# A change to a kernel

A Trainium2 kernel in raw Bass. Each change is traced through the code before it is run; then its result is given, and at the end why.

## The inputs

From the reference program:

~~~python
D_MODEL = 1024
BATCH = 1
SEQ = 2048
DEPTH = 1
DEC_BATCH = 8
DEC_SEQ = 1
PAST_LEN = 4096
PAGE_SIZE = 128
HEAD_DIM = D_MODEL // 8
HEADS_PER_GROUP = 4
ATTN_PATTERNS = ((128, 1), (512, 4), (2048, 16))
N_ATTN_GROUPS = len(ATTN_PATTERNS)
QKV_WIDTH = N_ATTN_GROUPS * HEADS_PER_GROUP * HEAD_DIM
ATTN_WIDTH = HEADS_PER_GROUP * HEAD_DIM
POOL_WINDOWS = (2, 4, 8, 16)
N_POOL_GROUPS = len(POOL_WINDOWS)
POOL_GROUP_DIM = D_MODEL // 8
POOL_WIDTH = N_POOL_GROUPS * POOL_GROUP_DIM
POOL_STATE = max(POOL_WINDOWS) - 1
Q_BLOCK = 128
IN_WIDTH = 3 * QKV_WIDTH + ATTN_WIDTH + 2 * POOL_WIDTH + 2 * D_MODEL
EPS = 1e-6
kernel_name = 'dilated_attn_pool_gated_hybrid_step'
_drawn_inputs = setup_inputs
def setup_inputs(seed: int = 0) -> dict:
    key = jax.random.key(seed)
    ks = jax.random.split(key, 24)
    f32 = jnp.float32
    nrm = lambda k, shape, s: jax.random.normal(k, shape, f32) * s
    kv_shape = lambda w: (DEPTH, DEC_BATCH, min(w, PAST_LEN), 2, HEADS_PER_GROUP, HEAD_DIM)
    return {
        'x_prompt': nrm(ks[0], (BATCH, SEQ, D_MODEL), 1.0),
        'x_sample': nrm(ks[1], (DEC_BATCH, DEC_SEQ, D_MODEL), 1.0),
        'state_kv_w128': nrm(ks[2], kv_shape(ATTN_PATTERNS[0][0]), 1.0),
        'state_kv_w512': nrm(ks[3], kv_shape(ATTN_PATTERNS[1][0]), 1.0),
        'state_kv_w2048': nrm(ks[4], kv_shape(ATTN_PATTERNS[2][0]), 1.0),
        'state_pool': nrm(ks[5], (DEPTH, DEC_BATCH, POOL_STATE, POOL_WIDTH), 1.0),
        'c_prompt': nrm(ks[6], (BATCH, D_MODEL), 1.0),
        'c_sample': nrm(ks[7], (DEC_BATCH, D_MODEL), 1.0),
        'norm_g': 1.0 + nrm(ks[8], (DEPTH, D_MODEL), 0.02),
        'w_ada': nrm(ks[9], (DEPTH, D_MODEL, 3 * D_MODEL), D_MODEL ** -0.5),
        'b_ada': nrm(ks[10], (DEPTH, 3 * D_MODEL), 0.02),
        'w_in': nrm(ks[11], (DEPTH, D_MODEL, IN_WIDTH), D_MODEL ** -0.5),
        'q_gain': 1.0 + nrm(ks[12], (DEPTH, N_ATTN_GROUPS, HEAD_DIM), 0.02),
        'k_gain': 1.0 + nrm(ks[13], (DEPTH, N_ATTN_GROUPS, HEAD_DIM), 0.02),
        'w_pool': nrm(ks[14], (DEPTH, N_POOL_GROUPS, POOL_GROUP_DIM, POOL_GROUP_DIM), POOL_GROUP_DIM ** -0.5),
        'b_pool': nrm(ks[15], (DEPTH, N_POOL_GROUPS, POOL_GROUP_DIM), 0.02),
        'pool_scale': 1.0 + nrm(ks[16], (DEPTH, POOL_WIDTH), 0.02),
        'w_a_out': nrm(ks[17], (DEPTH, ATTN_WIDTH, D_MODEL), ATTN_WIDTH ** -0.5),
        'w_b_out': nrm(ks[18], (DEPTH, POOL_WIDTH, D_MODEL), POOL_WIDTH ** -0.5),
        'w_out': nrm(ks[19], (DEPTH, D_MODEL, D_MODEL), D_MODEL ** -0.5),
    }
def setup_inputs(seed=0):
    import zlib
    import numpy as np
    out = dict(_drawn_inputs(seed))
    spreads = {}
    factors = {'norm_g': 3.421, 'q_gain': 8.0, 'k_gain': 4.5, 'b_pool': 8.0, 'pool_scale': 8.0}
    for name, (base, spread) in spreads.items():
        noise = np.random.default_rng([zlib.crc32(name.encode()), seed]).standard_normal(out[name].shape)
        drawn = base * np.exp(spread * noise) if base else spread * noise
        out[name] = __import__('jax').numpy.asarray(drawn.astype(out[name].dtype))
    for name, factor in factors.items():
        out[name] = (out[name] * factor).astype(out[name].dtype)
    return out
~~~

## The kernel

This version passes the check below. Parts that the changes do not touch are left out, as marked.

~~~python
from contextlib import ExitStack
import concourse.bass as bass
from concourse import mybir
F32 = mybir.dt.float32
F32R = mybir.dt.float32r
ALU = mybir.AluOpType
ACT = mybir.ActivationFunctionType
AX = mybir.AxisListType
P = 128
D = 1024
KT = D // P
SEQ = 2048
NS = 8
TT = SEQ + NS
HEADS, GROUPS, E = 4, 3, 128
PATTERNS = ((128, 1), (512, 4), (2048, 16))
BLOCKS = SEQ // P
CH = 512
NCH = SEQ // CH
NBC = 5
BCH = -(-TT // NBC)
CQ, CK, CV, CZA, CU, CZB, CGA = 0, 1536, 3072, 4608, 5120, 5632, 6144
POOLS = (2, 4, 8, 16)
PADU = 16
NPS = 15
EPS = 1e-6
MASKED = -1e30
LEAD = 16
LEAD_DMA = 16
# ... lines 30 to 41 left out
def build(nc, x_prompt, x_sample, state_kv_w128, state_kv_w512, state_kv_w2048, state_pool, c_prompt, c_sample,
# ... lines 43 to 50 left out
    w_in_v = w_in[0].rearrange("(k p) c -> p k c", p=P)
    o_dram = nc.dram_tensor("o_dram", [SEQ, NO, OW], F32, kind="Internal").ap()
    bT_dram = nc.dram_tensor("bT_dram", [4, P, TT], F32, kind="Internal").ap()
    gT_dram = nc.dram_tensor("gT_dram", [20, P, TT], F32, kind="Internal").ap()
    qkv_dram = nc.dram_tensor("qkv_dram", [NO, SEQ, 3 * E], F32, kind="Internal").ap()
    samp_dram = nc.dram_tensor("samp_dram", [NS, 3, NO, E], F32, kind="Internal").ap()
    gate_dram = nc.dram_tensor("gate_dram", [1 + NS, D], F32, kind="Internal").ap()
# ... lines 58 to 65 left out
    with whole:
        def scope(stack):
            def sb(name, shape, dt=F32, side=None):
                return stack.enter_context(nc.sbuf_tensor(name, shape, dt, side=side))
            def ps(name, shape, dt=F32):
                return stack.enter_context(nc.psum_tensor(name, shape, dt))
            def sem(name):
                one = nc.alloc_semaphore(name=name)
                if stack is not whole:
                    phase_sems.append(one)
                return one
            return sb, ps, sem
        keep_sb, _, keep_sem = scope(whole)
# ... lines 79 to 83 left out
        late = keep_sem("late")
        big = ExitStack()
        whole.enter_context(big)
        big_sb, _, _ = scope(big)
        with ExitStack() as before_h:
            early = scope(before_h)[0]("early", [P, 2 * KT, TT])
# ... lines 90 to 96 stand in the diff
def finish(nc, scope, v):
    hH, hL, ident, vecT, aTs = (v[n] for n in ("hH", "hL", "ident", "vecT", "aTs"))
# ... lines 99 to 106 stand in the diff
    with both, stack:
        both_sb, _, _ = scope(both)
        cH = both_sb("m_wH", [P, KT, TT], F32R)
        with ExitStack() as same_place:
            c_raw = scope(same_place)[0]("m_raw", [P, KT, TT])
# ... lines 112 to 132 stand in the diff
            pool_sb, _, _ = scope(pooling)
            uT = pool_sb("uT", [P, PADU + TT], side="right")
            run = [pool_sb(f"run{i}", [P, PADU + SEQ], side="right") for i in range(2)]
            mixed = pool_sb("mixed", [P, TT], side="right")
            zS = pool_sb("zS", [P, TT], side="right")
        ol, cw = combine_tiles(both_sb)
        kt = [sb(f"kt{g}", [P, HE]) for g in range(GROUPS)]
# ... lines 140 to 155 stand in the diff
        pp = [ps(f"pp{i}", [P, 512]) for i in range(NBC)]
        ppool = [ps(f"ppool{i}", [P, 512]) for i in range(2)]
        psA = ps("d_psA", [P, 512])
        w_landed = [sem(f"wb_landed{i}") for i in range(2)]
        w_hi, w_lo, proj_done, evac = (sem(n) for n in ("w_hi", "w_lo", "proj_done", "evac"))
        out_stored = [sem(f"out_stored{i}") for i in range(NBC)]
# ... lines 162 to 171 left out
        q_landed = [sem(f"q_landed{g}") for g in range(GROUPS)]
        v_landed = [[sem(f"v_landed{i}_{g}") for g in range(GROUPS)] for i in range(2)]
        def cols_of(c):
            return slice(c * BCH, min((c + 1) * BCH, TT))
        def width(c):
            return cols_of(c).stop - cols_of(c).start
# ... lines 178 to 186 stand in the diff
            return strided(rows, 0, P, d)
        stack.close()
        m = combine(nc, scope, {**v, "wH": cH, "wL": cL, "w_raw": c_raw, "ol": ol, "cw": cw})
        LAST = 2 * NBC
        SPILLED = END0 - 2 * PAIRS
        with nc.Block() as block:
            @block.sync
            def _(sp):
# ... lines 195 to 201 stand in the diff
                        sp.wait_ge(gated, m + 1)
                        sp.dma_start(bT_dram[p, :, cols_of(c)], gst[m % 2][:, 0:width(c)]).then_inc(b_stored[m % 2], 16)
                def keys(b):
                    for g in range(GROUPS):
                        sp.wait_ge(scored, after(b * GROUPS + (g - GROUPS)))
# ... lines 207 to 237 left out
                sp.dma_start(snew_dram.rearrange("b h g -> b (h g)"), snew[:, :, :].rearrange("b h g -> b (h g)")).then_inc(snew_out, 16)
                sp.wait_ge(snew_out, 16)
                sp.dma_start(scn[:, :], snew_dram.rearrange("b h g -> (b h) g")).then_inc(snew_in, 16)
                sp.wait_ge(tail_ready, 2)
                sp.dma_start(pool_p, urow[:, :]).then_inc(late, 16)
                sp.dma_start(pool_s[:, NPS - 1, :], usrow[:, :]).then_inc(late, 16)
# ... lines 244 to 255 stand in the diff
                sp.wait_ge(pn_out, 16)
                sp.dma_start(pn[:, :], pnew_dram.rearrange("b h g -> b (h g)")).then_inc(pn_in, 16)
                with sp.Fori(0, 2) as i:
# ... lines 259 to 263 left out
                load(END0, 0, gate_column(END0))
                load(END0 + 1, 1, gate_column(END0 + 1))
# ... lines 266 to 276 stand in the diff
                    for c in range(NBC - 1):
                        sp.wait_ge(proj_done, after(END0 * NBC + 2 * c + 1))
                        load_weights(c)
                    sp.wait_ge(proj_done, after(END0 * NBC + LAST - 1))
                    for i in range(NBC):
                        sp.wait_ge(out_stored[i], LEAD_DMA + 16 * (SPILLED + 2))
# ... lines 283 to 288 left out
            def _(pool):
                nc.gpsimd.memset(uT[:, 0:PADU], 0.0).then_inc(pad_ready, 1)
                for t in range(PADU):
                    nc.gpsimd.memset(recip[:, t:t + 1], 1.0 / (t + 1)).then_inc(pad_ready, 1)
                nc.gpsimd.memset(pick[:, :], 0.0).then_inc(pick_ready, 1)
                pool.wait_ge(pick_ready, 1)
                nc.gpsimd.memset(pick[:, NS - 1:NS], 1.0).then_inc(pick_ready, 1)
                def split_hi(n, slot, landed):
# ... lines 297 to 317 stand in the diff
                    steps[0] += 1
# ... lines 319 to 363 left out
                def weigh(b, i):
                    for g in range(GROUPS):
                        dve.wait_ge(v_landed[i][g], (b - i) * 8 + 16)
                        rows = vt[i][g][:, :].rearrange("p (h e) -> p h e", e=E)
                        scaled = nc.vector.tensor_tensor(rows, rows, pT[:, g, b * HEADS:(b + 1) * HEADS].unsqueeze(2).to_broadcast([P, HEADS, E]),
                                                         ALU.mult)
# ... lines 370 to 377 stand in the diff
                dve.wait_ge(pad_ready, 1 + PADU)
                for p in range(PAIRS):
# ... lines 380 to 388 left out
                nc.vector.tensor_copy(urow[:, :], ppool[0][0:NPS, :]).then_inc(tail_ready, 1)
# ... lines 390 to 392 left out
                nc.vector.tensor_reduce(snew[:, :, :].rearrange("b h g -> b g h"), q_new[:, :, :].rearrange("b (g h) e -> b g h e", h=HEADS),
# ... lines 394 to 403 stand in the diff
                nc.vector.tensor_reduce(st[:, 0:1], scr[:, :], AX.X, ALU.max)
                chained(nc.vector.tensor_reduce(st[:, 1:2], scn[:, :], AX.X, ALU.max))
                chained(nc.vector.tensor_tensor(st[:, 5:6], st[:, 0:1], st[:, 1:2], ALU.max))
                nc.vector.tensor_scalar(st[:, 2:3], st[:, 5:6], -1.0, None, ALU.mult).then_inc(max_ready, 1)
# ... lines 408 to 448 left out
            def _(act):
# ... lines 450 to 457 stand in the diff
                for p in range(PAIRS):
                    if p:
                        act.wait_ge(mix_ready, p)
                    for c in range(NBC):
                        chunk(2 * p, c, uT[:, PADU + c * BCH:PADU + c * BCH + width(c)], ACT.Copy)
                    if p:
# ... lines 464 to 485 stand in the diff
                    act.wait_ge(out_stored[i], LEAD_DMA + 16 * (SPILLED + q // NBC))
# ... lines 487 to 493 stand in the diff
                def end(weights_hi, pooling_hi, attention_hi):
# ... lines 495 to 509 left out
            def _(pe):
                pe.sem_inc(proj_done, LEAD)
                pe.sem_inc(pv_used, LEAD)
                def project(n, slot):
                    pe.wait_ge(w_lo, after(n))
                    for c in range(NBC):
                        pe.wait_ge(evac, after(n * NBC + (c - NBC)))
                        three_pass(nc, pp[c][:, 0:width(c)], [(wH[slot][:, k, :], wL[slot][:, k, :], hH[:, k, cols_of(c)], hL[:, k, cols_of(c)])
                                                              for k in range(KT)]).then_inc(proj_done, 1)
# ... lines 519 to 549 left out
                pe.wait_ge(tail_saved, PAIRS)
                pe.wait_ge(biased, NBC * PAIRS)
                for g in range(4):
# ... lines 553 to 560 stand in the diff
                pe.wait_ge(scored, after(NS * GROUPS - 1))
                pe.wait_ge(tail_ready, 2)
                for g in range(GROUPS):
# ... lines 564 to 582 left out
                def end(transposes):
                    for q in range(LAST):
                        last(q)
                        if q == 3:
                            pe.wait_ge(a_rows, 1)
                            for h in range(HEADS):
                                done = nc.tensor.transpose(ppool[0][:, h * NS:(h + 1) * NS], a_new[:, h * E:(h + 1) * E], ident[0:NS, 0:NS])
                            done.then_inc(aT_done, 1)
                        if q in (5, 7):
# ... lines 592 to 600 stand in the diff
    m, l = o[:, :, E + 1:E + 2].rearrange("p n o -> p (n o)"), o[:, :, E:E + 1].rearrange("p n o -> p (n o)")
    by_head = lambda ap: ap.rearrange("p (g h) -> p h g", h=HEADS)
    as_groups = lambda ap: ap.rearrange("p (g h) -> p g h", h=HEADS)
    over = lambda ap: ap.unsqueeze(1).to_broadcast([P, GROUPS, HEADS])
    row = lambda k: cw[:, k, :]
# ... lines 606 to 617 left out
def three_pass(nc, out, terms, before=None):
    last = None
    for i, (sH, sL, mH, mL) in enumerate(terms):
        if before:
            before(i)
        nc.tensor.matmul(out, sH, mH, start=(i == 0), stop=False)
        nc.tensor.matmul(out, sH, mL, start=False, stop=False)
        last = nc.tensor.matmul(out, sL, mH, start=False, stop=(i == len(terms) - 1))
    return last
def shifted_copy(eng, v, g, b, done, piece=0, pieces=1):
# ... lines 628 to 631 left out
    def flat(a):
# ... lines 633 to 636 left out
def attend(nc, scope, v):
    hH, hL, hs, ident = v["hH"], v["hL"], v["hs"], v["ident"]
# ... lines 639 to 643 left out
    w_in_v, o_dram, samp_dram, bulk, qkv_dram = v["w_in_v"], v["o_dram"], v["samp_dram"], v["bulk"], v["qkv_dram"]
    SAMP = BLOCKS
    units = [(g, h) for g in (2, 1, 0) for h in range(HEADS)]
    UNITS = len(units)
    UNIT = BLOCKS + 1
    STEPS = UNITS * UNIT
# ... lines 650 to 655 stand in the diff
        return (r + d * P * n + d * (P - 1)) // P
# ... lines 657 to 679 left out
    SAMP_T, GATE_AT, GATE_OUT, SPLIT_AT, FIRST_SPLIT_AT = 0, (3, 4), 5, 4, 12
# ... lines 681 to 687 stand in the diff
    def hi_by(n):
# ... lines 689 to 691 left out
    def written(n):
# ... lines 693 to 698 stand in the diff
        wst, wL, wH = [], [], []
        for i in range(2):
            with ExitStack() as same_place:
                wst.append(scope(same_place)[0](f"a_wst{i}", [P, KT, 3, P]))
            if i == 1:
                with ExitStack() as same_place:
                    first_sb, _, _ = scope(same_place)
                    x_first = first_sb("x_first", [P, XC, D])
# ... lines 707 to 712 stand in the diff
            first_sb, _, _ = scope(same_place)
# ... lines 714 to 717 left out
        with ExitStack() as same_place:
            first_sb, _, _ = scope(same_place)
# ... lines 720 to 735 left out
        with ExitStack() as same_place:
            first_sb, _, _ = scope(same_place)
# ... lines 738 to 741 left out
        pp = [ps(f"a_pp{i}", [P, 512]) for i in range(2)]
# ... lines 743 to 776 left out
        h_hi = {who: sem(f"h_hi_{who}") for who in ("act", "dve")}
# ... lines 778 to 784 stand in the diff
        t_done, t_evac, s_done, s_masked, max_neg, exp_done, pt_done, pt_evac, pv_done, o_evac = (
# ... lines 786 to 788 left out
        landed = [sem(f"qkv_landed{i}") for i in range(RIN)]
# ... lines 790 to 808 stand in the diff
                    g, h = units[u]
                    slot = n % RS
                    sp.wait_ge(qk_normed, n + 1)
                    sp.wait_ge(act_read, n + 1)
                    if b < BLOCKS:
                        sp.dma_start(qkv_dram[u, b * P:(b + 1) * P, :], qkv[:, slot, :, :].rearrange("p i e -> p (i e)")).then_inc(rows_written[slot], 16)
# ... lines 815 to 820 left out
                def load_block(j):
                    u, b = attention[j]
                    g = units[u][0]
                    r, d, n, _ = block_tokens(g, b)
# ... lines 825 to 853 left out
                for s in range(ALL):
                    u, b = divmod(s, UNIT)
                    if s == GATE_OUT + 2:
# ... lines 857 to 864 stand in the diff
                        load_block(at_slot[s + AHEAD])
                    piece, at = divmod(s, PACE)
# ... lines 867 to 876 stand in the diff
                    sp.wait_ge(kv_stored[i], 16 * kept(n))
            @block.gpsimd
            def _(pool):
# ... lines 880 to 890 left out
                def make_mask():
# ... lines 892 to 896 left out
                                            base=0, pattern=[[1, P]], channel_multiplier=-1).then_inc(mask_step, 1)
# ... lines 898 to 906 stand in the diff
                    nc.gpsimd.tensor_tensor(rs[0:rows, s % 2, :], ms[0:rows, s % 2, :], mhalf[0:rows, :], ALU.pow).then_inc(powered, 1)
# ... lines 908 to 915 left out
                for s in range(STEPS):
# ... lines 917 to 919 left out
                    if s == SAMP_T + 1:
                        pool.wait_ge(samp_step, 2)
                        nc.gpsimd.tensor_copy(hs[:, :, 0:NS], hs_t[:, :, :])
                        nc.gpsimd.tensor_copy(hH[:, :, SEQ:TT], hs_t[:, :, :]).then_inc(samp_hi, 1)
                    for u, k in splits_at(s):
# ... lines 925 to 930 stand in the diff
                act.dma_start(rows[24:32, :], v["norm_g"][0].rearrange("(a b) -> a b", b=P)).then_inc(rows_in, 16)
                act.wait_ge(c_landed, 32)
                nc.scalar.activation(c_sig, c_in, ACT.Sigmoid).then_inc(c_sigm, 1)
# ... lines 934 to 1003 left out
                def output(j):
                    u, b = attention[j]
                    g, h = units[u]
                    r, d, n, _ = block_tokens(g, b)
                    act.wait_ge(pv_done, j + 1)
# ... lines 1009 to 1014 stand in the diff
# ... lines 1015 to 1020 left out
                    if s - 1 in at_slot:
# ... lines 1022 to 1027 stand in the diff
            def _(dve):
                def x_means(ts):
                    for t in ts:
                        dve.wait_ge(x_squared, t + 1)
                        nc.vector.tensor_scalar(x_ms[:, t:t + 1], x_ss[:, t:t + 1], 1.0 / D, EPS, ALU.mult, ALU.add).then_inc(x_mean, 1)
# ... lines 1033 to 1036 left out
                def split_h(n):
                    tc, k = divmod(n, KT)
                    cols = slice(tc * CH, (tc + 1) * CH)
# ... lines 1040 to 1042 left out
                    if hi_by(n) == "dve":
                        nc.vector.tensor_copy(hH[:, k, cols], hst[n % SR][:, :]).then_inc(h_hi["dve"], 1)
                    dve.wait_ge(h_hi[hi_by(n)], hi_count(n))
                    nc.vector.tensor_tensor(hL[:, k, cols], hst[n % SR][:, :], hH[:, k, cols].bitcast(F32), ALU.subtract).then_inc(h_lo, 1)
                def gate_out(j):
# ... lines 1048 to 1056 stand in the diff
                        dve.wait_ge(low_read, s // UNIT + 1)
                        nc.vector.tensor_tensor(s_sum[:, :], pp[s % 2][0:NS, 0:3 * P], s_low[:, :], ALU.add).then_inc(samp_summed, 1)
# ... lines 1059 to 1120 left out
                for s in range(ALL + DRAIN):
# ... lines 1122 to 1142 left out
                    if s == SAMP_T + 2:
                        dve.wait_ge(samp_hi, 1)
                        nc.vector.tensor_tensor(hL[:, :, SEQ:TT], hs_t[:, :, :], hH[:, :, SEQ:TT].bitcast(F32), ALU.subtract)
                        nc.vector.tensor_tensor(hs[:, :, LOW:], hs_t[:, :, :], hH[:, :, SEQ:TT].bitcast(F32), ALU.subtract).then_inc(samp_lo, 1)
                    if s == GATE_OUT:
                        dve.wait_ge(bg_landed, 16 * CG)
                        dve.wait_ge(w_ada_used, 2 * KT)
                        for j in range(CG):
# ... lines 1151 to 1156 stand in the diff
                    u, b = divmod(s, UNIT)
                    if s >= 2:
                        pe.wait_ge(act_read, s - 1)
                        pe.wait_ge(qk_normed, s - 1)
                    if s == SAMP:
                        pe.wait_ge(samp_lo, 1)
                    if b == SAMP:
                        for k in range(KT):
                            nc.tensor.matmul(pp[s % 2][0:LOW + NS, 0:3 * P], hs[:, k, :], wH[u % 2][:, k, :], start=(k == 0), stop=False)
                            last = nc.tensor.matmul(pp[s % 2][0:LOW + NS, 0:3 * P], hs[:, k, :], wL[u % 2][:, k, :], start=False, stop=(k == KT - 1))
                        last.then_inc(proj_done, 1)
                        return
                    cols = slice(b * P, (b + 1) * P)
                    def split(k):
                        if s < NX and s % XC == 0:
                            pe.wait_ge(h_lo, s // XC * KT + k + 1)
                        if b == 0:
# ... lines 1174 to 1179 stand in the diff
                        pe.wait_ge(t_evac, j)
# ... lines 1181 to 1204 left out
                def row(k, out, weights, n, cols):
# ... lines 1206 to 1243 left out
                    x_transposes(n)
# ... lines 1245 to 1250 stand in the diff
                        pe.wait_ge(xs_normed, 1)
# ... lines 1252 to 1267 left out
                    if s - 2 in at_slot:
# ... lines 1269 to 1275 stand in the diff
    wH, wL, w_raw, ol, cw = (v[n] for n in ("wH", "wL", "w_raw", "ol", "cw"))
    o_dram, bT_dram, gT_dram, gate_dram = v["o_dram"], v["bT_dram"], v["gT_dram"], v["gate_dram"]
    xp, yp, xs, ys = v["xp"], v["yp"], v["xs"], v["ys"]
    NT, CW = 2, 2 * P
    CS = CW + NS
    NC = SEQ // CW
    RG, RA = 4, 4
# ... lines 1283 to 1302 stand in the diff
        pT = ps("c_pT", [P, 512])
# ... lines 1304 to 1327 left out
        def sync(sp, end):
# ... lines 1329 to 1348 left out
            def load_weights(n):
                cols = pieces[n]
# ... lines 1351 to 1389 left out
        def scalar(act, end):
# ... lines 1391 to 1402 left out
            def body(c, last, first=False):
                cols = CS if last else CW
# ... lines 1405 to 1429 left out
        def vector(dve, end):
# ... lines 1431 to 1443 left out
            def gate_a(c, i):
# ... lines 1445 to 1449 left out
                cols = slice(i * P, (i + 1) * P)
# ... lines 1451 to 1461 left out
            def branch(c, f, last):
                n = c * KT + f
                cols = CS if last else CW
# ... lines 1465 to 1581 left out
def kernel(**inputs):
# ... lines 1583 to 1588 left out
    for name in _INS:
        a = _np.ascontiguousarray(inputs[name])
        arrays[f"in_{name}_dram"] = a
        args.append(nc.dram_tensor(f"in_{name}_dram", a.shape, _mybir.dt.from_np(a.dtype), kind="ExternalInput").ap())
    for i, shape in enumerate(_OUTS):
        args.append(nc.dram_tensor(f"out_{i}_dram", shape, F32, kind="ExternalOutput").ap())
# ... lines 1595 to 1597 left out
~~~

## The check

Each version is built for the chip and then run in the instruction-level simulator with its race detector on. The run must end, and the outputs must be finite and agree with the reference within bounds. A version can fail by a data race, a semaphore race, a deadlock, NaN or inf, wrong values, a read of memory that it has not written, or a refusal by the build. The simulator fills memory that was never written with NaN and refuses most reads of bytes that still belong to an earlier tile.

## Change 1, to the kernel above

~~~diff
--- before.py
+++ after.py
@@ -90,7 +90,7 @@
         hH = big_sb("hH", [P, KT, TT], F32R)
         hL = big_sb("hL", [P, KT, TT], F32R)
         hs = big_sb("hs", [P, KT, LOW + NS], F32R)
-        w_first = attend(nc, scope, locals())
+        first_tiles = attend(nc, scope, locals())
         end_phase()
         big.close()
         finish(nc, scope, locals())
@@ -99,8 +99,8 @@
     w_in_v, bT_dram, gT_dram, bulk, late = (v[n] for n in ("w_in_v", "bT_dram", "gT_dram", "bulk", "late"))
     o_dram, samp_dram, snew_dram, pnew_dram, states = (v[n] for n in ("o_dram", "samp_dram", "snew_dram", "pnew_dram", "states"))
     pool_p, pool_s, state_pool = v["pool_p"][0, 0], v["pool_s"][0], v["state_pool"][0]
-    PAIRS, NF = 4, 28
-    SCORE0, SOFT0, VALUE0, END0 = 12, 20, 22, 26
+    PAIRS, NF = 4, 26
+    SCORE0, SOFT0, VALUE0, END0 = 10, 18, 20, 24
     BH = NS * HEADS
     HE = HEADS * E
     both, stack = ExitStack(), ExitStack()
@@ -112,21 +112,26 @@
         cL = both_sb("m_wL", [P, KT, TT], F32R)
         sb, ps, sem = scope(stack)
         sb("hs_place", [P, KT, LOW + NS])
-        sb("wst", [P, 2, KT, P])
-        wst = branch_staging(v["w_first"])
-        wH = [sb(f"wH{i}", [P, KT, P], F32R) for i in range(2)]
-        wL = [sb(f"wL{i}", [P, KT, P], F32R) for i in range(2)]
         gst = [sb(f"gst{i}", [P, BCH]) for i in range(2)]
         pst = [sb(f"pst{i}", [P, BCH]) for i in range(2)]
         ost = [sb(f"ost{i}", [P, BCH]) for i in range(NBC)]
         wpool = sb("wpool", [P, 4, P])
-        recip = sb("recip", [P, PADU])
-        pick = sb("pick", [P, 2 * NS - 1])
         sp_rows = sb("sp_rows", [NS * NPS, 4 * P])
         spT = sb("spT", [P, 4, NS * NPS])
+        urow = sb("urow", [NPS, 4 * P])
         s_sum = sb("s_sum", [P, 2, NS])
         utail = sb("utail", [P, 4, NPS + NS])
-        urow = sb("urow", [NPS, 4 * P])
+        recip = sb("recip", [P, PADU])
+        pick = sb("pick", [P, 2 * NS])
+        sc = sb("sc", [P, GROUPS, BH])
+        pT = sb("pT", [P, GROUPS, BH])
+        snew = sb("snew", [NS, HEADS, GROUPS])
+        scn = sb("scn", [BH, GROUPS])
+        st = sb("st", [BH, 8])
+        pcn = sb("pcn", [BH, GROUPS])
+        sb("pad", [P, 8])
+        sb("tiles_place", [P, 6, KT, P])
+        wst, wH, wL = ([w[:, i, :, :] for i in range(2)] for w in v["first_tiles"])
         usrow = sb("usrow", [NS, 4 * P])
         pooling = ExitStack()
         with pooling:
@@ -140,16 +145,10 @@
         qb = [sb(f"qb{g}", [P, HE]) for g in range(GROUPS)]
         vt = (kt, qb)
         prod = sb("prod", [P, HE])
-        sc = sb("sc", [P, GROUPS, BH])
         q_new = sb("q_new", [NS, NO, E])
         kv_new = sb("kv_new", [NS, NO, E])
-        snew = sb("snew", [NS, HEADS, GROUPS])
         scr = sb("scr", [BH, GROUPS * P])
-        scn = sb("scn", [BH, GROUPS])
-        st = sb("st", [BH, 8])
         pcr = sb("pcr", [BH, GROUPS * P])
-        pcn = sb("pcn", [BH, GROUPS])
-        pT = sb("pT", [P, GROUPS, BH])
         pn = sb("pn", [NS, NO])
         a_new = q_new[:, :, :].rearrange("b n e -> b (n e)")[:, 0:HE]
         zs = sb("zs", [P, 4, NS])
@@ -178,9 +177,9 @@
         def column(n):
             if n < 2 * PAIRS:
                 return (CU, CZB)[n % 2] + n // 2 * P
-            return CZA + (n - 2 * PAIRS) * P if n < 2 * PAIRS + 4 else gate_column(n)
+            return CZA + (n - 2 * PAIRS) * P if n < SCORE0 else gate_column(n)
         def gate_column(n):
-            return n * P + (CGA - (2 * PAIRS + 4) * P)
+            return n * P + (CGA - SCORE0 * P)
         def carried(g, b, which):
             W, d = PATTERNS[g]
             rows = states[g][0, bass.ds(b, 1), :, which, :, :].rearrange("o w h e -> (o w) (h e)")
@@ -195,7 +194,7 @@
                 def load(n, slot, col):
                     sp.wait_ge(w_lo, after(n - 2))
                     apart(sp, v["passed"])
-                    sp.dma_start(wst[slot][:, :, :], w_in_v[:, :, bass.ds(col, P)]).then_inc(w_landed[slot], 16)
+                    sp.dma_start(wst[slot], w_in_v[:, :, bass.ds(col, P)]).then_inc(w_landed[slot], 16)
                 def store_b(p):
                     for c in range(NBC):
                         m = p * NBC + c
@@ -244,12 +243,10 @@
                 with sp.Fori(0, NS // 2) as i:
                     n = i * 2 + SCORE0
                     for j in range(2):
-                        load(n + j, j, gate_column(n + j))
+                        load(n + (2 + j), j, gate_column(n + (2 + j)))
                         keys(i * 2 + j)
                         shifted_copy(sp, v, 0, i * 2 + j, bulk)
-                load(SOFT0, 0, gate_column(SOFT0))
-                load(SOFT0 + 1, 1, gate_column(SOFT0 + 1))
-                sp.wait_ge(out_stored[NBC - 1], LEAD_DMA + 16 * 4)
+                sp.wait_ge(out_stored[NBC - 1], LEAD_DMA + 16 * 2)
                 sp.dma_start(zs[:, :, :], gT_dram[0:4, :, SEQ:TT].rearrange("f p t -> p f t")).then_inc(zs_in, 16)
                 sp.wait_ge(p_ready, 2)
                 sp.dma_start(pnew_dram.rearrange("b h g -> (b h) g"), pcn[:, :]).then_inc(pn_out, 16)
@@ -266,11 +263,11 @@
                 def end(branch_inputs, attention, gates, load_weights):
                     sp.wait_ge(pv_used, after(NS - 1))
                     for c in range(NBC):
-                        sp.wait_ge(out_stored[c], LEAD_DMA + 16 * 4)
+                        sp.wait_ge(out_stored[c], LEAD_DMA + 16 * 2)
                     for i in range(2):
                         sp.wait_ge(b_stored[i], 16 * PAIRS * NBC // 2)
+                    sp.wait_ge(late, 48)
                     branch_inputs(0)
-                    sp.wait_ge(late, 48)
                     sp.wait_ge(w_lo, after(END0 + 1))
                     sp.wait_ge(out_stored[0], LEAD_DMA + 16 * (VALUE0 + 1 - 2 * PAIRS))
                     gates(0, range(3))
@@ -297,21 +294,20 @@
                     pool.wait_ge(w_landed[slot], landed)
                     pool.wait_ge(proj_done, after((n - 1) * NBC - 1))
                     apart(pool, v["passed"])
-                    nc.gpsimd.tensor_copy(wH[slot][:, :, :], wst[slot][:, :, :]).then_inc(w_hi, 1)
-                pool.wait_ge(w_hi, 1)
-                split_hi(1, 1, 16)
+                    nc.gpsimd.tensor_copy(wH[slot], wst[slot]).then_inc(w_hi, 1)
+                pool.sem_inc(w_hi, 2)
                 with pool.Fori(1, NF // 2) as i:
                     split_hi(i * 2, 0, i * 16 + 16)
                     split_hi(i * 2 + 1, 1, i * 16 + 16)
                 m["gpsimd"](pool)
             @block.vector
             def _(dve):
-                dve.sem_inc(w_lo, LEAD)
+                dve.sem_inc(w_lo, LEAD + 2)
                 dve.sem_inc(scored, LEAD)
                 def split_lo(n, slot):
                     dve.wait_ge(w_hi, n + 1)
                     dve.wait_ge(proj_done, after((n - 1) * NBC - 1))
-                    nc.vector.tensor_tensor(wL[slot][:, :, :], wst[slot][:, :, :], wH[slot][:, :, :].bitcast(F32),
+                    nc.vector.tensor_tensor(wL[slot], wst[slot], wH[slot].bitcast(F32),
                                             ALU.subtract).then_inc(w_lo, 1)
                 steps = [0]
                 def chained(ins):
@@ -370,8 +366,6 @@
                     chained(scaled)
                     chained(nc.vector.tensor_tensor(vt[i][0][:, :], vt[i][0][:, :], vt[i][1][:, :], ALU.add))
                     nc.vector.tensor_tensor(vt[i][0][:, :], vt[i][0][:, :], vt[i][2][:, :], ALU.add).then_inc(v_weighed, 1)
-                split_lo(0, 0)
-                split_lo(1, 1)
                 dve.wait_ge(spT_done, 1)
                 nc.vector.tensor_copy(spT[:, :, :].rearrange("p g r -> p (g r)"), ppool[1][:, 0:4 * NS * NPS]).then_inc(spT_ready, 1)
                 dve.wait_ge(spT_ready, 1)
@@ -394,10 +388,8 @@
                                         AX.X, ALU.add).then_inc(snew_ready, 1)
                 with dve.Fori(0, NS // 2) as i:
                     for j in range(2):
-                        split_lo(i * 2 + (SCORE0 + j), j)
                         score(i * 2 + j)
-                split_lo(SOFT0, 0)
-                split_lo(SOFT0 + 1, 1)
+                        split_lo(i * 2 + (SCORE0 + 2 + j), j)
                 dve.wait_ge(scT_done, 1)
                 chained(nc.vector.tensor_copy(scr[:, :], ppool[0][0:BH, 0:GROUPS * P]))
                 dve.wait_ge(snew_in, 16)
@@ -450,8 +442,6 @@
                 act.sem_inc(evac, LEAD)
                 for c in range(NBC):
                     act.sem_inc(out_stored[c], LEAD_DMA)
-                act.wait_ge(w_landed[0], 16)
-                nc.scalar.activation(wH[0][:, :, :], wst[0][:, :, :], ACT.Copy).then_inc(w_hi, 1)
                 def chunk(n, c, out, func):
                     act.wait_ge(proj_done, after(n * NBC + c))
                     nc.scalar.activation(out, pp[c][:, 0:width(c)], func).then_inc(evac, 1)
@@ -464,22 +454,22 @@
                         act.wait_ge(gated, NBC * p)
                     for c in range(NBC):
                         chunk(2 * p + 1, c, zS[:, cols_of(c)], ACT.Silu)
-                def spilled(n, func):
+                def spilled(n, row, func):
                     for c in range(NBC):
                         act.wait_ge(out_stored[c], n * 16 + (LEAD_DMA - 16 * 2 * PAIRS))
                         chunk(n, c, ost[c][:, 0:width(c)], func)
                         act.wait_ge(evac, after(n * NBC + c))
-                        act.dma_start(gT_dram[bass.ds(n - 2 * PAIRS, 1), :, cols_of(c)].rearrange("a p t -> p (a t)"),
+                        act.dma_start(gT_dram[bass.ds(row, 1), :, cols_of(c)].rearrange("a p t -> p (a t)"),
                                       ost[c][:, 0:width(c)]).then_inc(out_stored[c], 16)
-                with act.Fori(0, 4) as i:
-                    spilled(i + 2 * PAIRS, ACT.Silu)
+                with act.Fori(0, 2) as i:
+                    spilled(i + 2 * PAIRS, i, ACT.Silu)
                 with act.Fori(0, 8) as i:
-                    spilled(i + SCORE0, ACT.Sigmoid)
+                    spilled(i + SCORE0, i + 4, ACT.Sigmoid)
                 act.wait_ge(max_ready, 1)
                 nc.scalar.activation(pcr[:, :], scr[:, :], ACT.Exp, bias=st[:, 2:3], accum_out=st[:, 3:4]).then_inc(dexp, 1)
                 nc.scalar.activation(pcn[:, :], scn[:, :], ACT.Exp, bias=st[:, 2:3], accum_out=st[:, 4:5]).then_inc(dexp, 1)
                 with act.Fori(0, 6) as i:
-                    spilled(i + SOFT0, ACT.Sigmoid)
+                    spilled(i + SOFT0, i + (4 + SOFT0 - SCORE0), ACT.Sigmoid)
                 def last(q):
                     c, t = divmod(q, 2)
                     i = q % NBC
@@ -487,7 +477,7 @@
                     act.wait_ge(proj_done, after(END0 * NBC + q))
                     nc.scalar.activation(ost[i][:, 0:width(c)], pp[i][:, 0:width(c)], ACT.Sigmoid).then_inc(evac, 1)
                     act.wait_ge(evac, after(END0 * NBC + q))
-                    act.dma_start(gT_dram[SPILLED + t, :, cols_of(c)], ost[i][:, 0:width(c)]).then_inc(out_stored[i], 16)
+                    act.dma_start(gT_dram[SPILLED + 2 + t, :, cols_of(c)], ost[i][:, 0:width(c)]).then_inc(out_stored[i], 16)
                 def group_exp(i):
                     act.wait_ge(ol_diff, i + 1)
                     nc.scalar.activation(cw[:, i, 2, :], cw[:, i, 1, :], ACT.Exp).then_inc(ol_exp, 1)
@@ -553,8 +543,6 @@
                     nc.tensor.transpose(ppool[0][0:NPS, g * P:(g + 1) * P], utail[:, g, 0:NPS], ident[:, :])
                     last = nc.tensor.transpose(ppool[1][0:NS, g * P:(g + 1) * P], utail[:, g, NPS:], ident[:, :])
                 last.then_inc(tail_T, 1)
-                project(2 * PAIRS + 2, 0)
-                project(2 * PAIRS + 3, 1)
                 with pe.Fori(0, NS // 2) as i:
                     project(i * 2 + SCORE0, 0)
                     project(i * 2 + (SCORE0 + 1), 1)
@@ -592,9 +580,6 @@
                             transposes(q // 2 - 2)
                     pe.wait_ge(evac, after(END0 * NBC + LAST - 2))
                 m["tensor"](pe, end)
-def branch_staging(w_first):
-    flat = w_first[:, :, :, :].rearrange("p k i c -> p (k i c)")
-    return [flat[:, i * KT * P:(i + 1) * KT * P].rearrange("p (k c) -> p k c", c=P) for i in range(2)]
 def combine_tiles(sb):
     return [sb(f"ol{i}", [P, NO, OW], side="right") for i in range(2)], sb("cw", [P, 2, 5, NO], side="right")
 def sum_groups(nc, o, cw, chained, diff_ready, wait_exp):
@@ -650,6 +635,8 @@
     PIECES = 8
     PACE = STEPS // (NS * PIECES)
     RS, RIN, RT, RP, RO = 4, 9, 4, 2, 6
+    TAIL = (2, 3)
+    TAILS = len(TAIL) * NBC
     LAG, AHEAD, DRAIN = 3, 2, 4
     def last_row_block(g, b):
         r, d, n, _ = block_tokens(g, b)
@@ -681,7 +668,7 @@
     WEIGHTS_AT, FIRST_WEIGHTS_AT = 1, 8
     def splits_at(s):
         u, b = divmod(s, UNIT)
-        if u + 1 >= UNITS:
+        if u + 1 > UNITS:
             return []
         ks = [b - SPLIT_AT] if u else [2 * (b - FIRST_SPLIT_AT), 2 * (b - FIRST_SPLIT_AT) + 1]
         return [(u + 1, k) for k in ks if 0 <= k < KT]
@@ -693,6 +680,16 @@
         return sum(m % UNIT != SAMP for m in range(n % RS, n, RS))
     def kept(n):
         return sum(is_stored(m) if m % UNIT != SAMP else 2 for m in range(n % RS, n, RS))
+    def columns_of(u):
+        if u == UNITS:
+            return [CZA + f * P for f in TAIL]
+        g, h = units[u]
+        return [c0 + (g * HEADS + h) * E for c0 in (CQ, CK, CV)]
+    def tail_at(s):
+        return s - STEPS if 0 <= s - STEPS < TAILS else None
+    def tail_cols(n):
+        c = n % NBC
+        return slice(c * BCH, min((c + 1) * BCH, TT))
     stack = ExitStack()
     with stack:
         sb, ps, sem = scope(stack)
@@ -707,6 +704,11 @@
                     xst = first_sb("xst", [NS, D])
                     b_gate = first_sb("b_gate", [P, GC])
                     gate_sb = first_sb("gate_sb", [P, GC])
+                with ExitStack() as same_place:
+                    next_sb, _, _ = scope(same_place)
+                    next_st = next_sb("next_st", [P, 2, KT, P])
+                    next_H = next_sb("next_H", [P, 2, KT, P], F32R)
+                    next_L = next_sb("next_L", [P, 2, KT, P], F32R)
             wL.append(sb(f"a_wL{i}", [P, KT, 3 * P], F32R))
             wH.append(sb(f"a_wH{i}", [P, KT, 3 * P], F32R))
         with ExitStack() as same_place:
@@ -778,7 +780,8 @@
         samp_T, samp_step, samp_hi, samp_lo = (sem(n) for n in ("samp_T", "samp_step", "samp_hi", "samp_lo"))
         gain_in, mask_step, mhalf_ready, gain_ready = (sem(n) for n in ("gain_in", "mask_step", "mhalf_ready2", "gain_ready"))
         w_landed = [sem(f"aw_landed{i}") for i in range(2)]
-        w_hi, w_lo, next_in = sem("aw_hi"), sem("aw_lo"), sem("next_in")
+        w_hi, w_lo, next_in, next_hi, tail_evac = (sem(n) for n in ("aw_hi", "aw_lo", "next_in", "next_hi", "tail_evac"))
+        tail_stored = [sem(f"tail_stored{i}") for i in range(2)]
         low_read, samp_summed = sem("low_read"), sem("samp_summed")
         proj_done, squared, act_read, meaned, powered, qk_normed = (
             sem(n) for n in ("a_proj_done", "a_squared", "act_read", "a_meaned", "a_powered", "qk_normed"))
@@ -790,19 +793,20 @@
         o_stored = [sem(f"o_stored{i}") for i in range(RO)]
         def three(ap):
             return ap.rearrange("p (i c) -> p i c", c=P)
+        def tail_out(n):
+            cols = tail_cols(n)
+            return wst[0][:, n % 2 * 4:n % 2 * 4 + 4, 2, 0:(cols.stop - cols.start) // 4]
         with nc.Block() as block:
             @block.sync
             def _(sp):
                 def load_weights(u):
-                    g, h = units[u]
                     if u >= 2:
                         sp.wait_ge(proj_done, (u - 1) * UNIT)
                     elif u == 1:
                         sp.wait_ge(hT_done, KT)
                         sp.wait_ge(samp_T, 1)
                         sp.wait_ge(gate_stored, 16 * CG)
-                    for i, c0 in enumerate((CQ, CK, CV)):
-                        c0 += (g * HEADS + h) * E
+                    for i, c0 in enumerate(columns_of(u)):
                         sp.dma_start(wst[u % 2][:, :, i, :], w_in_v[:, :, c0:c0 + E]).then_inc(w_landed[u % 2], 16)
                 def store(n):
                     u, b = divmod(n, UNIT)
@@ -857,8 +861,12 @@
                         sp.wait_ge(gate_ready, CG)
                         for j in range(CG):
                             sp.dma_start(gate_dram[:, j * GC:(j + 1) * GC], gate_sb[j * COLS:j * COLS + NC, :]).then_inc(gate_stored, 16)
-                    if b == (WEIGHTS_AT if u else FIRST_WEIGHTS_AT) and u + 1 < UNITS:
+                    if b == (WEIGHTS_AT if u else FIRST_WEIGHTS_AT) and u + 1 <= UNITS:
                         load_weights(u + 1)
+                    if s == STEPS:
+                        sp.wait_ge(proj_done, STEPS)
+                        for i, c0 in enumerate((CU, CZB)):
+                            sp.dma_start(next_st[:, i, :, :], w_in_v[:, :, c0:c0 + P]).then_inc(next_in, 16)
                     if 0 < s <= STEPS:
                         store(s - 1)
                     if s + AHEAD in at_slot:
@@ -867,10 +875,6 @@
                     if at == 0 and piece < NS * PIECES:
                         sp.wait_ge(proj_done, s + 1)
                         shifted_copy(sp, v, 2, piece // PIECES, bulk, piece % PIECES, PIECES)
-                sp.wait_ge(proj_done, (UNITS - 1) * UNIT)
-                for i, c0 in enumerate((CU, CZB)):
-                    sp.dma_start(branch_staging(wst[0])[i], w_in_v[:, :, c0:c0 + P]).then_inc(next_in, 16)
-                sp.wait_ge(next_in, 32)
                 for i in range(RS):
                     n = STEPS + (i - STEPS) % RS
                     sp.wait_ge(rows_written[i], 16 * written(n))
@@ -898,9 +902,10 @@
                     nc.gpsimd.affine_select(out=mask[:, P:2 * P], in_=mask[:, P:2 * P], compare_op=ALU.is_ge, fill=-MASKED,
                                             base=0, pattern=[[-1, P]], channel_multiplier=1).then_inc(mask_step, 1)
                 def split_hi(u, k):
+                    n = len(columns_of(u))
                     if k == 0:
-                        pool.wait_ge(w_landed[u % 2], 48 * (u // 2 + 1))
-                    nc.gpsimd.tensor_copy(three(wH[u % 2][:, k, :]), wst[u % 2][:, k, :, :]).then_inc(w_hi, 1)
+                        pool.wait_ge(w_landed[u % 2], 48 * (u // 2) + 16 * n)
+                    nc.gpsimd.tensor_copy(three(wH[u % 2][:, k, 0:n * P]), wst[u % 2][:, k, 0:n, :]).then_inc(w_hi, 1)
                 def power(s):
                     rows = P if s % UNIT < BLOCKS else NS
                     pool.wait_ge(meaned, s + 1)
@@ -925,6 +930,8 @@
                         split_hi(u, k)
                     if s == UNIT - 1:
                         make_mask()
+                pool.wait_ge(next_in, 32)
+                nc.gpsimd.tensor_copy(next_H[:, :, :, :], next_st[:, :, :, :]).then_inc(next_hi, 1)
             @block.scalar
             def _(act):
                 act.dma_start(rows[0:24, :], v["b_ada"][0].rearrange("(a b) -> a b", b=P)).then_inc(rows_in, 16)
@@ -1009,6 +1016,15 @@
                     nc.scalar.activation(ot[:, j % RO, 0:E], po[j % 2][:, 0:E], ACT.Copy).then_inc(o_evac, 1)
                     act.wait_ge(o_evac, j + 1)
                     act.dma_start(strided(o_dram, r + d * P * n, P, d)[:, g * HEADS + h, :], ot[:, j % RO, :]).then_inc(o_stored[j % RO], 16)
+                def tail_read(n):
+                    cols = tail_cols(n)
+                    out = tail_out(n)
+                    act.wait_ge(proj_done, STEPS + n + 1)
+                    if n >= 2:
+                        act.wait_ge(tail_stored[n % 2], 16 * (n // 2))
+                    nc.scalar.activation(out, pp[n % 2][:, 0:cols.stop - cols.start].rearrange("p (a t) -> p a t", a=4), ACT.Silu).then_inc(tail_evac, 1)
+                    act.wait_ge(tail_evac, n + 1)
+                    act.dma_start(v["gT_dram"][TAIL[n // NBC], :, cols].rearrange("p (a t) -> p a t", a=4), out).then_inc(tail_stored[n % 2], 16)
                 for s in range(ALL + DRAIN):
                     if s < STEPS:
                         project_read(s)
@@ -1022,6 +1038,10 @@
                         exponent(at_slot[s - 1])
                     if s - 3 in at_slot:
                         output(at_slot[s - 3])
+                    if tail_at(s) is not None:
+                        tail_read(tail_at(s))
+                for i in range(2):
+                    act.wait_ge(tail_stored[i], 16 * (TAILS // 2))
                 for i in range(RO):
                     act.wait_ge(o_stored[i], 16 * (NB // RO))
             @block.vector
@@ -1048,9 +1068,10 @@
                     at = slice(j * COLS, j * COLS + NC)
                     nc.vector.tensor_tensor(gate_sb[at, :], ps_gate[at, 0:GC], b_gate[at, :], ALU.add).then_inc(gate_ready, 1)
                 def split_lo(u, k):
+                    n = len(columns_of(u))
                     dve.wait_ge(w_hi, u * KT + k + 1)
-                    nc.vector.tensor_tensor(three(wL[u % 2][:, k, :]), wst[u % 2][:, k, :, :],
-                                            three(wH[u % 2][:, k, :]).bitcast(F32), ALU.subtract).then_inc(w_lo, 1)
+                    nc.vector.tensor_tensor(three(wL[u % 2][:, k, 0:n * P]), wst[u % 2][:, k, 0:n, :],
+                                            three(wH[u % 2][:, k, 0:n * P]).bitcast(F32), ALU.subtract).then_inc(w_lo, 1)
                 def mean(s):
                     rows = P if s % UNIT < BLOCKS else NS
                     if rows == NS:
@@ -1151,6 +1172,8 @@
                             gate_out(j)
                     for u, k in splits_at(s):
                         split_lo(u, k)
+                dve.wait_ge(next_hi, 1)
+                nc.vector.tensor_tensor(next_L[:, :, :, :], next_st[:, :, :, :], next_H[:, :, :, :].bitcast(F32), ALU.subtract)
             @block.tensor
             def _(pe):
                 def project(s):
@@ -1174,6 +1197,17 @@
                             pe.wait_ge(w_lo, u * KT + k + 1)
                     three_pass(nc, pp[s % 2][:, 0:3 * P], [(hH[:, k, cols], hL[:, k, cols], wH[u % 2][:, k, :], wL[u % 2][:, k, :])
                                                                 for k in range(KT)], split).then_inc(proj_done, 1)
+                def tail_product(n):
+                    i, cols = n // NBC, tail_cols(n)
+                    if n == 0:
+                        pe.wait_ge(w_lo, (UNITS + 1) * KT)
+                    if n < 2:
+                        pe.wait_ge(act_read, STEPS + n - 1)
+                        pe.wait_ge(qk_normed, STEPS + n - 1)
+                    else:
+                        pe.wait_ge(tail_evac, n - 1)
+                    three_pass(nc, pp[n % 2][:, 0:cols.stop - cols.start], [(wH[0][:, k, i * P:(i + 1) * P], wL[0][:, k, i * P:(i + 1) * P],
+                                                                             hH[:, k, cols], hL[:, k, cols]) for k in range(KT)]).then_inc(proj_done, 1)
                 def transposes(j):
                     pe.wait_ge(landed[j % RIN], 16 * (j // RIN + 1))
                     if j:
@@ -1245,6 +1279,8 @@
                 for s in range(ALL + DRAIN):
                     if s < STEPS:
                         project(s)
+                    if tail_at(s) is not None:
+                        tail_product(tail_at(s))
                     for n in parts(s):
                         x_transposes(n)
                     if s == SAMP_T:
@@ -1269,7 +1305,7 @@
                         probs_T(at_slot[s - 2])
                     if s - 3 in at_slot:
                         values(at_slot[s - 3])
-    return wst[0]
+    return next_st, next_H, next_L
 def combine(nc, scope, v):
     ident, aTs = v["ident"], v["aTs"]
     w_a, w_b, w_o = ((v[n][0]).rearrange("(k p) c -> p k c", p=P) for n in ("w_a_out", "w_b_out", "w_out"))
@@ -1283,20 +1319,22 @@
     stack = ExitStack()
     with stack:
         sb, ps, sem = scope(stack)
-        gl = [sb(f"gl{i}", [P, 2, CS]) for i in range(RG - 1)]
-        m32 = [sb(f"m32{i}", [P, CS]) for i in range(2)]
-        gl.append(sb(f"gl{RG - 1}", [P, 2, CS]))
+        gl = [sb(f"gl{i}", [P, 2, CS]) for i in range(RG)]
+        gate_b = sb("gate_b", [P, D])
+        gm = [sb("gm0", [P, 2, CS])]
+        m32 = [sb("m320", [P, CS])]
+        sb("c_pad", [P, 132])
+        abH = sb("abH", [P, KT, CS], F32R)
+        abL = sb("abL", [P, KT, CS], F32R)
         xl = [sb(f"xl{i}", [P, D]) for i in range(NT)]
         yst = [sb(f"yst{i}", [P, D]) for i in range(NT)]
-        mH = sb("mH", [P, KT, CS], F32R)
-        mL = sb("mL", [P, KT, CS], F32R)
-        gm = [sb(f"gm{i}", [P, 2, CS]) for i in range(2)]
-        gate_b = sb("gate_b", [P, D])
+        m32.append(sb("m321", [P, CS]))
         bl = sb("bl", [P, 4, CS])
         zl = sb("zl", [P, 4, CW])
         a32 = sb("a32", [P, 4, CS])
-        abH = sb("abH", [P, KT, CS], F32R)
-        abL = sb("abL", [P, KT, CS], F32R)
+        mH = sb("mH", [P, KT, CS], F32R)
+        mL = sb("mL", [P, KT, CS], F32R)
+        gm.append(sb("gm1", [P, 2, CS]))
         pa = ps("c_pa", [P, RA, 512])
         ps("c_unused", [P, 512])
         py = [ps(f"c_py{i}", [P, 512]) for i in range(2)]
~~~

### Trace

1. The diff, in order.
   - `w_first` becomes `first_tiles`.
   - `finish` has NF=26 and SCORE0/SOFT0/VALUE0/END0 = 10/18/20/24.
   - The staging tiles become views of `next_st`, `next_H` and `next_L`, held by `tiles_place`. Small tiles move and `pad` is new.
   - `column`, the score loop's loads and splits, the `out_stored` waits, the place of the `late` wait and the `gT_dram` rows change.
   - The first two splits are replaced by `sem_inc`.
   - `attend` gains a 13th weight set (columns CZA+256 and CZA+384), ten tail products in `pp`, `tail_read`, four semaphores and the next-tile split.
   - `combine` reorders its tiles.

2. Tail weight load. UNIT=17, UNITS=12, STEPS=204. At s=188 (u=11, b=1) `load_weights(12)` waits `proj_done` >= 187, so unit 10, the last user of slot 0, is finished. Two DMAs follow. Slot 0 had six units x 48 = 288, and the wait is 48*6+32 = 320, the full sum. The Trainium skill's DMA page warns about partial counts on a shared semaphore; the full total leaves none.

3. Splits. `wst[0]` closes its scope before `wL[0]` opens, so both hold the same 12288 bytes and the subtraction is in place. `splits_at` gives (12, 0..7) for b=4..11 of u=11; at u=12, 13 > 12 returns []. DVE waits `w_hi` >= 97..104, and `w_lo` ends at 104 = (12+1)*8. The first tail product waits for exactly that.

4. Does a tail product overwrite a PSUM bank in use? n=0 uses `pp[0]`, last used by s=202; it waits `act_read` and `qk_normed` >= 203. n=1 uses `pp[1]`, last used by s=203; it waits for 204. n=2 waits `tail_evac` >= 1, and n=9 waits >= 8. Every reader is covered. Widths are 412, 412, 412, 412 and 408, below 512, so each output stays in one bank.

5. `tail_out` writes third-column bytes of `wst[0]`, which are `wL[0][:, k, 256:384]`. Tail products read only columns 0:256. Unit 10's reads ended before the load. 412/4=103 and 408/4=102 fit in 128. n=2 waits `tail_stored[0]` >= 16 and n=9 waits `tail_stored[1]` >= 64, each the exact count of earlier stores in that half. The final 80 per semaphore matches five stores.

6. Can the tail deadlock? PE at s=204+n needs `tail_read(n-2)`, placed at ACT's s-2 after `output(at_slot[s-5])`; PE issued that work earlier. For n=0 and 1 the wait has the form of the ordinary `qk_normed` >= s-1. The loop must reach s=213. ALL is on a left-out line. Unit 3 of group 2 needs all its rows, so attention starts near slot 69, and one block a slot carries the last of 192 to about 212. With DRAIN=4 the loop then covers 213, and s == STEPS falls inside `range(ALL)`.

7. Next tiles. Three tiles of 8192 bytes occupy the 24576 bytes of `wL[1]` and `wH[1]`. SP waits `proj_done` >= 204, the end of unit 11, before loading. Pool waits `next_in` 32 and DVE waits `next_hi`. The final DVE subtraction has no semaphore; `nc.Block`'s exit and `end_phase()` must order it before PE reads it. `end_phase` is left out. The starting `sem_inc` would not do it by itself.

8. Is `tiles_place` where those bytes are? `next_st` starts 24576 bytes after `hs`. With 32-byte rounding, after `hs_place` in `finish`: gst and pst 4*1664, ost 8320, wpool 2048, sp_rows 2048, spT 1920, urow 2048, s_sum 64, utail 384, recip 64, pick 64, sc 384, pT 384, snew 64, scn 32, st 32, pcn 32 and pad 32. The sum is 24576. The addresses meet exactly, and no new small tile lies on preserved weights.

9. Space. 24576 bytes of old staging and weights become 24576 of `tiles_place`; the other tiles of `finish` keep their rounded sizes and only move. The larger later region grows by the 32-byte pad. The full total depends on left-out tiles and cannot be formed.

10. Branch counts. `w_lo` starts at LEAD+2 and `w_hi` at 2, both tiles being split already, and tile 2's `w_hi` wait is 3. The loads of 10 and 11 are on left-out lines that formerly covered tiles to 11; `column` now sends them to gate columns 0 and 1. The loop loads 12..19, DVE splits 12..19 and PE projects 10..17.

11. Does split-after-score close a cycle? SP loads 12, issues `keys(0)`, loads 13, issues `keys(1)`. Load 14 needs split 12, which follows score 0, whose keys are issued already. Last trip: split 19 needs tile 17 projected, and PE does that before it waits on the last score. No cycle.

12. Rows. Tiles 8,9 go to rows 0,1; 10..17 to 4..11; 18..23 to 12..17; the final pair to 18,19; `attend` fills 2,3. SPILLED=16, so each `out_stored` ends at 18 stores. `zs` waits for two, which covers rows 0 and 1. `gates(0)` waits for 20+1-8 = 13 stores, tiles 8..20, up to row 14, as before.

13. Combine aliases. gl0..gl3 end at 8448, gate_b at 12544, gm0 at 14656, m320 at 15712, and with c_pad abH starts at 16256, where `ost` ends. abL ends at 33152, over pT and early staging. xl and yst end at 49536, over weights. bl starts at 50592, past the tiles' end at 50432 but over `usrow`, stored under `late`. The moved `late` 48 wait precedes `branch_inputs(0)` and closes that.

14. gl0..gl2 end at 6336, before `ost` at 7936, so early gate loads miss live output staging. gate_b now lies over ost0..2, and its load is left out. Its old place, about 48064 to 52160, lay over `usrow` and the first keys, so a load before `end` would have raced already; one after `end` follows all `out_stored` waits. mH and mL lie over q_new and kv_new, whose a_new is transposed at q=3.

15. Weighing. No printed line gives a fault. What remains is the unseen gate_b load, the unsignalled final subtraction, ALL, and 32 bytes of space. The riskiest new access is the aliased `next_st` load into `wL[1]`, closed by `sp.wait_ge(proj_done, STEPS)`. The byte-exact layout and matching counts point to a pass.

Verdict before the run: it passes the check (chance of passing: 80 in 100).

### Result

The version failed with a data race.

~~~text
RaceCondition: Single-core race (core 0)
WRITE(gm0) without proper synchronization with prior op READ(ost2) that updates out_stored2 to 304, but this WRITE only waited on out_stored2 >= 288 since its last clear or decrement (32 increments before that are not counted). The prior op is SDMA packets on HWDGE queue of Activation (qActDynamicHW) engines 0,1,2,3,4,5,6,7,8,9,10,11,12,13,14,15 (#298 on engine 0).
Prior Instruction I-20953 : ACT DMACopy wait:S[evac]>=144 out=[dt.float32@gT_dram_set+5001428:[[2056, 128], [1, 412]]] in=[dt.float32@ost2_set:[[412, 128], [1, 412]]] queue=qActDynamicHW mode=Copy oob_is_err=True cce_op=AluOpType.bypass single_packet=False ant_dge_precooked=True  update:S[out_stored2]+=16
Current Instruction I-20149 : DVE TensorTensor wait:S[gl_in0]>=16 out=[dt.float32@gm0_set:[[528, 128], [264, 2], [1, 256]]] in=[dt.float32@c_pa_set:[[2048, 128], [1, 512]], dt.float32@gl0_set:[[528, 128], [264, 2], [1, 256]]] op=AluOpType.mult  update:S[c_gmul]++1
~~~

## Trying a fix

DVE writes `gm0` while the last store from `ost2` may still read it. `last(7)` waits for `out_stored2` >= 16+16*17 = 288 and then issues the store that reaches 304. PE's `end` waits only for evacuations through q=8, so the first products give DVE 288 but not 304; `gl_in0` belongs to an early gate load. The new order puts `gm0` at bytes 12544 to 14656, over `ost2` (11264 to 12928) and `ost3`, and `m320` at 14656, over `ost4`: the same slip. With no wait added, `gm0` and `m320`, which the first branch writes, must avoid `ost` (7936 to 16256). `m320` fits below it, `gm0` in the old weights. `yst0`, needed only after later gate loads, takes bytes over `ost`; `gl3` moves over `wst`/`wH`, as before the change. This keeps the overlap.

~~~diff
--- before.py
+++ after.py
@@ -1320,13 +1320,15 @@
     with stack:
         sb, ps, sem = scope(stack)
-        gl = [sb(f"gl{i}", [P, 2, CS]) for i in range(RG)]
+        gl = [sb(f"gl{i}", [P, 2, CS]) for i in range(RG - 1)]
+        m32 = [sb("m320", [P, CS])]
         gate_b = sb("gate_b", [P, D])
-        gm = [sb("gm0", [P, 2, CS])]
-        m32 = [sb("m320", [P, CS])]
-        sb("c_pad", [P, 132])
+        yst = [sb("yst0", [P, D])]
+        sb("c_pad", [P, 168])
         abH = sb("abH", [P, KT, CS], F32R)
         abL = sb("abL", [P, KT, CS], F32R)
+        gl.append(sb(f"gl{RG - 1}", [P, 2, CS]))
         xl = [sb(f"xl{i}", [P, D]) for i in range(NT)]
-        yst = [sb(f"yst{i}", [P, D]) for i in range(NT)]
+        yst.append(sb("yst1", [P, D]))
+        gm = [sb("gm0", [P, 2, CS])]
         m32.append(sb("m321", [P, CS]))
         bl = sb("bl", [P, 4, CS])
~~~

`m320` ends at 7392, below `ost`, and `abH` still starts at 16256. `gm0` lies at 47552 to 49664 over weights whose last products precede its own on PE. `bl` starts at 50720, past the staging tiles, and the region ends at 82272, 128 bytes more but under the 82368 that `finish` already uses. The risks are the unseen `gate_b` and `xl` loads, and a second fault hidden by the first; a pass is more likely than not. Chance of passing: 77 in 100.

The patched version passed the check.

The run confirms that the new placing passes the check; the patched version was not run on a chip. It cures the fault by placement and adds no wait, so the branches may still start before the last stores; the price is 128 bytes. `m320` moved too, but no run tested that move alone. "`yst0`, needed only after later gate loads" and "`gl_in0` belongs to an early gate load" rest on left-out lines, so both are likely only. `gm0` also shared 64 bytes with `ost4`.

## Why change 1 failed

A compute engine may write a tile over staging that a DMA stores only if its first write is ordered after the store's completion. In the version before the change `gm` followed `mL`, above the end of `ost`, so those writes needed no such order. PE's last printed wait, on `evac` through q=8, shows that `ost2` was filled for the last time, not that its last store has read it; it does not even cover the fill of `ost4` at q=9. By the Trainium skill's DMA page, only the full semaphore count shows that a DMA is finished. On a chip the product could therefore overwrite gate values before the store reads them.

The trace in hindsight. Step 13 went wrong. It wrote "gm0 at 14656, m320 at 15712" as end addresses and noted that `abH` starts "where `ost` ends", so it had both tiles inside the `ost` range, yet never asked what orders their first writes after the last stores. Step 14 examined the `gl` tiles, `gate_b`, `mH` and `mL`, but not `gm0` or `m320`. Step 15 then said that no printed line gives a fault and called the `next_st` load the riskiest new access.

Step 12 had counted 18 stores for each `out_stored`. SP's `end` issues `branch_inputs(0)`, `gates(0, range(3))` and `load_weights(c)` before its loop over `SPILLED + 2`. Comparing that order, and PE's wait on `evac`, with `last(q)` shows a store that may be in flight when the first products begin.

The final DVE subtraction of step 7 also stands in the patched version and is no fault there.

To carry over. When a layout change puts a tile over staging that an earlier phase stores by DMA, compare what the new writer's waits imply, directly or through other engines, with the staging's final store count. A semaphore showing that the staging was filled does not show that it was read out.
